# A change to a kernel

A Trainium2 kernel in Tile for eight cores. Each change is traced through the code before it is run; then its result is given, and at the end why.

## The inputs

From the reference program:

~~~python
D_MODEL = 1024
BATCH = 1
SEQ = 1024
DEPTH = 1
GRID_W = 64
CTX_LEN = 256
HEAD_DIM = 64
NA_HEADS = 8
NA_WIDTH = NA_HEADS * HEAD_DIM
NA_WIN_H = 8
NA_WIN_W = 16
HY_WIDTH = D_MODEL // 2
HY_ORDER = 2
HY_SHORT = 3
HY_EMB = 33
HY_BANDS = (HY_EMB - 1) // 2
HY_FFN = 64
HY_FAST_DECAY = 0.3
HY_SLOW_DECAY = 1.5
HY_TARGET = 1e-2
HY_FILTER_SCALE = 0.008
HY_PROJ = (HY_ORDER + 1) * HY_WIDTH
FFN_HIDDEN = -(-(8 * D_MODEL) // (3 * 256)) * 256
N_MOD = 6
ROPE_THETA = 10000.0
RMS_EPS = 1e-6
NEG_INF = -1e30
IN_SPLITS = (NA_WIDTH, 2 * NA_WIDTH, 3 * NA_WIDTH, 3 * NA_WIDTH + HY_WIDTH,
             3 * NA_WIDTH + 2 * HY_WIDTH, 3 * NA_WIDTH + HY_PROJ, 3 * NA_WIDTH + HY_PROJ + D_MODEL)
IN_WIDTH = 3 * NA_WIDTH + HY_PROJ + 2 * D_MODEL
kernel_name = 'hybrid_na_hyena_dit_block'
_drawn_inputs = setup_float32
def setup_float32(seed: int = 0) -> dict:
    key = jax.random.key(0)
    ks = jax.random.split(key, 32)
    f32 = jnp.float32
    def nrm(k, shape, scale):
        return jax.random.normal(k, shape, f32) * scale
    return {
        'x': nrm(ks[0], (BATCH, SEQ, D_MODEL), 1.0),
        'c': nrm(ks[1], (BATCH, D_MODEL), 1.0),
        'ctx': nrm(ks[2], (BATCH, CTX_LEN, D_MODEL), 1.0),
        'c_ctx': nrm(ks[3], (D_MODEL,), 1.0),
        'w_ada': nrm(ks[4], (DEPTH, D_MODEL, N_MOD * D_MODEL), D_MODEL ** -0.5),
        'b_ada': nrm(ks[5], (DEPTH, N_MOD * D_MODEL), 0.02),
        'norm1_g': 1.0 + nrm(ks[6], (DEPTH, D_MODEL), 0.02),
        'norm2_g': 1.0 + nrm(ks[7], (DEPTH, D_MODEL), 0.02),
        'w_in': nrm(ks[8], (DEPTH, D_MODEL, IN_WIDTH), D_MODEL ** -0.5),
        'na_rpb': nrm(ks[9], (DEPTH, NA_HEADS, 2 * NA_WIN_H - 1, 2 * NA_WIN_W - 1), 0.1),
        'hy_conv_w': nrm(ks[10], (DEPTH, HY_SHORT, HY_PROJ), HY_SHORT ** -0.5),
        'hy_conv_b': nrm(ks[11], (DEPTH, HY_PROJ), 0.02),
        'hy_ffn_w1': nrm(ks[12], (DEPTH, HY_EMB, HY_FFN), HY_EMB ** -0.5),
        'hy_ffn_b1': nrm(ks[13], (DEPTH, HY_FFN), 0.1),
        'hy_ffn_w2': nrm(ks[14], (DEPTH, HY_FFN, HY_FFN), HY_FFN ** -0.5),
        'hy_ffn_b2': nrm(ks[15], (DEPTH, HY_FFN), 0.1),
        'hy_sin_freq': 1.0 + nrm(ks[16], (DEPTH, HY_FFN), 0.05),
        'hy_ffn_w3': nrm(ks[17], (DEPTH, HY_FFN, 2 * HY_ORDER * HY_WIDTH), HY_FILTER_SCALE),
        'hy_bias': nrm(ks[18], (DEPTH, HY_ORDER, HY_WIDTH), 0.2),
        'w_na_o': nrm(ks[19], (DEPTH, NA_WIDTH, D_MODEL), NA_WIDTH ** -0.5),
        'w_hy_o': nrm(ks[20], (DEPTH, HY_WIDTH, D_MODEL), HY_WIDTH ** -0.5),
        'w_out': nrm(ks[21], (DEPTH, D_MODEL, D_MODEL), D_MODEL ** -0.5),
        'ffn_w1': nrm(ks[22], (DEPTH, D_MODEL, FFN_HIDDEN), D_MODEL ** -0.5),
        'ffn_w3': nrm(ks[23], (DEPTH, D_MODEL, FFN_HIDDEN), D_MODEL ** -0.5),
        'ffn_w2': nrm(ks[24], (DEPTH, FFN_HIDDEN, D_MODEL), FFN_HIDDEN ** -0.5),
        'final_g': 1.0 + nrm(ks[25], (D_MODEL,), 0.02),
    }
def setup_float32(seed=0):
    import zlib
    import numpy as np
    out = dict(_drawn_inputs(seed))
    spreads = {}
    factors = {'norm1_g': 3.081, 'norm2_g': 6.051, 'na_rpb': 8.0, 'final_g': 2.835}
    for name, (base, spread) in spreads.items():
        noise = np.random.default_rng([zlib.crc32(name.encode()), seed]).standard_normal(out[name].shape)
        drawn = base * np.exp(spread * noise) if base else spread * noise
        out[name] = __import__('jax').numpy.asarray(drawn.astype(out[name].dtype))
    for name, factor in factors.items():
        out[name] = (out[name] * factor).astype(out[name].dtype)
    return out
def setup_inputs():
    return {k: jnp.asarray(v).astype(jnp.bfloat16) for k, v in setup_float32(0).items()}
~~~

## The kernel

This version passes the check below. Parts that the changes do not touch are left out, as marked.

~~~python
import math
import numpy as np
import ml_dtypes
import concourse.bass as bass
from concourse.libnrt import PhysicalAddress, get_dma_mask_from_physical, logical_to_physical_core_id
from concourse import mybir
F32 = mybir.dt.float32
BF = mybir.dt.bfloat16
ACT = mybir.ActivationFunctionType
ALU = mybir.AluOpType
AX = mybir.AxisListType
NEG = -1e30
GROUPS = [list(range(8))]
COLWIN = (0, 8, 24, 32)
def input_shard_spec():
    return {
        "na_rpb": (None, ("core_a", "core_b", "hbm"), None, None),
        "hy_bias": (None, None, ("core_a", "core_b", "hbm")),
        "w_ada": (None, None, ("core_a", "core_b", "hbm")),
        "b_ada": (None, ("core_a", "core_b", "hbm")),
    }
def _bf(a):
    return np.ascontiguousarray(np.asarray(a, np.float32)).astype(ml_dtypes.bfloat16)
def _constants():
    out = {}
    ident = np.eye(128, dtype=np.float32)
    selqI = np.zeros((128, 64), np.float32)
    selqP = np.zeros((128, 64), np.float32)
    selkI = np.zeros((128, 64), np.float32)
# ... lines 30 to 42 left out
    rows, cols = t // 64, t % 64
# ... lines 44 to 58 left out
    L = 1024
    tl = np.linspace(0.0, 1.0, L)
    w = 2.0 * math.pi * np.arange(L) / L
    bands = np.linspace(1e-4, 15, 16)
    z = np.concatenate([tl[:, None], np.cos(bands * w[:, None]), np.sin(-bands * w[:, None])], 1)
    zf = z.T.astype(np.float32)
    zh = zf.astype(ml_dtypes.bfloat16).astype(np.float32)
    out["z"] = _bf(np.concatenate([zh, zf - zh], 0))
    mn, mx = math.log(1e-2) / 1.5, math.log(1e-2) / 0.3
    deltas = np.abs(np.linspace(mn, mx, 512))
    decay = np.exp(-tl[:, None] * deltas) / 1024.0
    p = np.arange(128)[:, None]
    tile = np.arange(8)[None, :]
    tt = 256 * (tile % 4) + 2 * p + tile // 4
    out["decay"] = np.ascontiguousarray(decay[tt]).astype(np.float32)
    s = np.arange(512)
    f = np.arange(512)
    we = np.pi / 2048 * np.outer(2 * s, 2 * f + 1)
    wo = np.pi / 2048 * np.outer(2 * s + 1, 2 * f + 1)
    def blk(m):
        return m.reshape(4, 128, 512).transpose(1, 0, 2)
    ff = np.stack([blk(np.cos(we)), blk(np.sin(we)), blk(np.cos(wo)), blk(np.sin(wo))], 1)
    out["ff"] = _bf(ff.reshape(128, 4 * 4 * 512))
    fi = np.stack([blk(np.cos(we).T), blk(np.sin(we).T)], 1)
    out["fi"] = _bf(fi.reshape(128, 2 * 4 * 512))
    return out
def kernel(tc, ins, outs):
    nc = tc.nc
    out = outs[0]
    C = {k: nc.inline_tensor(v, name="cst_" + k) for k, v in _constants().items()}
    pid = nc.sync.partition_id()
    from contextlib import ExitStack
    W = {k: ins[k] for k in ins}
    w_in = W["w_in"][0].rearrange("(k p) n -> p k n", p=128)
    w_ada = W["w_ada"][0].rearrange("(k p) n -> p k n", p=128)
    es = ExitStack()
    per = es.enter_context(tc.sbuf_pool(name="per", bufs=1))
    wt = es.enter_context(tc.sbuf_pool(name="wt", bufs=15))
    def wslot(shape, name, dt=BF):
        return wt.tile(shape, dt, name=name, tag="w")
    dr = es.enter_context(tc.tile_pool(name="dr", bufs=1, space=bass.MemoryType.DRAM))
    def P(shape, dt, name, pool=per, **k):
        return pool.tile(shape, dt, name=name, **k)
    s1 = ExitStack()
    sL0 = ExitStack()
    sA = sL0.enter_context(tc.sbuf_pool(name="sE", bufs=1))
    sel = P([128, 384], BF, "sel")
    nc.sync.dma_start(out=sel[:], in_=C["sel"][:, :])
    ident = sel[:, 0:128]
    selqI, selqP = sel[:, 128:192], sel[:, 192:256]
    selkI, selkP = sel[:, 256:320], sel[:, 320:384]
    crow = P([16, 128], BF, "crow")
    nc.scalar.dma_start(out=crow[0:8, :], in_=W["c"][0].rearrange("(k p) -> k p", p=128))
    nc.scalar.dma_start(out=crow[8:16, :], in_=W["c_ctx"].rearrange("(k p) -> k p", p=128))
    t1d = dr.tile([64, 736], BF, name="t1d")
    nc.gpsimd.dma_start(out=t1d[:], in_=C["neg"][:, :])
    wads = []
    for h in range(2):
        wads.append(wslot([128, 4, 768], "wad"))
        nc.sync.dma_start(out=wads[h][:], in_=w_ada[:, 4 * h:4 * h + 4, :])
    frow = P([3, 128], BF, "frow")
    for i, nm in enumerate(("hy_sin_freq", "hy_ffn_b1", "hy_ffn_b2")):
        nc.gpsimd.dma_start(out=frow[i:i + 1, :].rearrange("a (g c) -> a g c", g=2), in_=W[nm][0:1, :].unsqueeze(1).to_broadcast([1, 2, 64]))
    zt = P([66, 1024], BF, "zt", sA)
    nc.scalar.dma_start(out=zt[:], in_=C["z"][:, :])
    def dup(ap, n):
        return bass.AP(ap.tensor, ap.offset, [[0, n]] + [list(a) for a in ap.ap])
    w1b = P([66, 64], BF, "w1b", sA)
    nc.scalar.dma_start(out=w1b[:], in_=dup(W["hy_ffn_w1"][0], 2))
    w2b = P([128, 64], BF, "w2b", sA)
    nc.scalar.dma_start(out=w2b[:], in_=dup(W["hy_ffn_w2"][0], 2))
    w3b = P([128, 4, 64], BF, "w3b", sA)
    w3d = W["hy_ffn_w3"][0].rearrange("h (a c) -> h a c", a=4)
    for g in range(2):
        nc.sync.dma_start(out=w3b[64 * g:64 * g + 64], in_=w3d[:, :, bass.ds(pid * 64, 64)])
    hyb = P([1, 128], BF, "hyb", sA)
    nc.scalar.dma_start(out=hyb[:], in_=W["hy_bias"].rearrange("a b c -> a (b c)"))
    decay = P([128, 8, 64], F32, "decay", sA)
    nc.sync.dma_start(out=decay[:], in_=C["decay"][:, :, bass.ds(pid * 64, 64)])
    bad = P([12, 128], BF, "bad")
    nc.scalar.dma_start(out=bad[:], in_=dup(W["b_ada"][0].rearrange("(b p) -> b p", p=128), 2))
    rows = P([25, 128], BF, "rows")
    nc.gpsimd.dma_start(out=rows[0:8, :], in_=W["norm1_g"][0].rearrange("(k p) -> k p", p=128))
    nc.gpsimd.dma_start(out=rows[8:16, :], in_=W["norm2_g"][0].rearrange("(k p) -> k p", p=128))
    cw9 = W["hy_conv_w"][0].rearrange("j (g n) -> (j g) n", g=3)
    for g in range(2):
        nc.sync.dma_start(out=rows[16:25, 64 * g:64 * g + 64], in_=cw9[:, bass.ds(pid * 64, 64)])
    mh = P([128, 1], F32, "mh")
    nc.vector.memset(mh[:], -0.5)
    psS = s1.enter_context(tc.psum_pool(name="psS", bufs=2))
    psM = s1.enter_context(tc.psum_pool(name="psM", bufs=4))
    def M(shape=(128, 512), dt=F32, name="M", tag="M"):
        return psM.tile(list(shape), dt, name=name, tag=tag)
# ... lines 152 to 154 left out
    for h in range(4):
        if h % 2 == 0:
            xh = wslot([128, 4, 1024], "xh")
        nc.sync.dma_start(out=xh[:, 2 * (h % 2):2 * (h % 2) + 2], in_=xd[:, 2 * h:2 * h + 2])
        xt += [xh[:, 2 * (h % 2) + i] for i in range(2)]
    wqk = wslot([128, 8, 6, 64], "wqk")
    wv = w_in[:, :, 0:3072].rearrange("p k (s n) -> p k s n", s=6)
    for s in range(6):
        nc.sync.dma_start(out=wqk[:, :, s, :], in_=wv[:, :, s, bass.ds(pid * 64, 64)])
    ffs = []
    for g in range(2):
        t_ = wslot([128, 2, 4, 512], "ff")
        nc.sync.dma_start(out=t_[:], in_=C["ff"][:, 4096 * g:4096 * g + 4096].rearrange("p (a b n) -> p a b n", a=2, b=4))
        ffs.append(t_)
    ff = [ffs[0][:, 0], ffs[0][:, 1], ffs[1][:, 0], ffs[1][:, 1]]
    rope = wslot([128, 2048], "rope", F32)
    nc.sync.dma_start(out=rope[:], in_=C["rope"][:, :])
    call = wslot([128, 2, 1024], "call")
    nc.sync.dma_start(out=call[:], in_=W["ctx"][0].rearrange("(t p) d -> p t d", p=128))
    ctxt = [call[:, T] for T in range(2)]
    xo = P([128, 1024], BF, "xo")
    nc.sync.dma_start(out=xo[:], in_=W["x"][0][bass.ds(pid * 128, 128), :])
    cbb = P([128, 192], BF, "cbb")
    cbv = W["hy_conv_b"][0:1, :].rearrange("a (g n) -> a g n", g=3)
    nc.sync.dma_start(out=cbb[:].rearrange("p (g c) -> p g c", g=3), in_=cbv[0][:, bass.ds(pid * 64, 64)].partition_broadcast(128))
    q_aug = P([80, 1024], BF, "q_aug")
    k_aug = P([80, 1024], BF, "k_aug")
    nc.sync.dma_start(out=q_aug[64:80, :], in_=C["aug"][:, 0:1024])
    nc.sync.dma_start(out=k_aug[64:80, :], in_=C["aug"][:, 1024:2048])
    rpb = W["na_rpb"]
    assert len(rpb.shape) == 4
    rp = rpb[:, :, :, :]
    for c_lo, c_hi in ((0, 8), (8, 16), (16, 32), (32, 48), (48, 57), (57, 64)):
# ... lines 188 to 191 left out
        if mid:
            for sub in range(c_lo, c_hi, 16):
                pass
        src = bass.AP(rp.tensor, rp.offset + st - c_lo + 15, [[31, 15], [0 if mid else -1, n], [1, 16]])
        dst = bass.AP(t1d.tensor, c_lo * 736 + 4 * 32 + st - c0, [[32, 15], [737 if mid else 736, n], [1, 16]])
        nc.gpsimd.dma_start(out=dst, in_=src)
    Bt = P([128, 8, 384], BF, "Bt")
    fi = wslot([128, 2, 4, 512], "fi")
    nc.sync.dma_start(out=fi[:], in_=C["fi"][:, :].rearrange("p (a b n) -> p a b n", a=2, b=4))
    for half in range(2):
        for b in range(4):
            d0 = 4 if half == 0 else 0
            src = bass.AP(t1d.tensor, 16 * b * 736 + d0 * 32, [[32, 8], [736, 16], [1, 384]])
            nc.sync.dma_start(out=Bt[:, half * 4 + b, :], in_=src)
    idf = P([128, 128], F32, "idf")
    nc.vector.tensor_copy(idf[:], ident)
    pc0 = M([128, 16], BF)
    nc.tensor.transpose(pc0[:, 0:16], crow[:], ident[0:16, 0:16])
    sil = P([128, 16], F32, "sil")
    nc.scalar.activation(sil[:], pc0[:, 0:16], ACT.Silu)
    silq = P([128, 8, 2, 2], BF, "silq")
    sv = sil[:].rearrange("p (v k) -> p k v", v=2)
    nc.vector.tensor_copy(silq[:, :, 0, :], sv)
    nc.vector.tensor_tensor(out=silq[:, :, 1, :], in0=sv, in1=silq[:, :, 0, :], op=ALU.subtract)
    pm = M([128, 6, 4])
    for b in range(6):
        for k in range(8):
            nc.tensor.matmul(pm[:, b, :], wads[k // 4][:, k % 4, 128 * b:128 * b + 128], silq[:, k].rearrange("p h v -> p (h v)"), start=(k == 0), stop=(k == 7))
    mlo = P([128, 6, 2], F32, "mlo")
    nc.vector.tensor_copy(mlo[:], pm[:, :, 2:4])
    mcol = P([128, 2, 6], F32, "mcol")
    nc.vector.tensor_tensor(out=mcol[:].rearrange("p v b -> p b v"), in0=pm[:, :, 0:2], in1=mlo[:], op=ALU.add)
    pmr = M([12, 128])
    nc.tensor.transpose(pmr[:, 0:128], mcol[:].rearrange("p v b -> p (v b)"), idf[:])
    mr = P([12, 128], F32, "mr")
    nc.vector.tensor_tensor(out=mr[:], in0=pmr[:, 0:128], in1=bad[:], op=ALU.add)
    mg = P([12, 8, 128], F32, "mg")
    with tc.collective(replica_groups=GROUPS, shared_outs=[mg[:]], sems=1) as cc:
        inc = cc.remote_dma_broadcast_einops(mg[:], mr[:], remote_sem=cc.sems[0], repeat="R p f -> S p R f")
        cc.wait_inc(cc.sems[0], inc, acquire=[mg[:]])
    pt = M([128, 28], BF)
    vec = P([128, 28], F32, "vec")
    nc.tensor.transpose(pt[:, 0:3], frow[:], ident[0:3, 0:3])
    nc.vector.tensor_copy(vec[:, 25:28], pt[:, 0:3])
    pt2 = M([128, 25], BF)
    nc.tensor.transpose(pt2[:, 0:25], rows[:], ident[0:25, 0:25])
    nc.vector.tensor_copy(vec[:, 0:25], pt2[:, 0:25])
    frq = P([128, 3], F32, "frq", sA)
    I2P = 1.0 / (2 * math.pi)
    nc.vector.tensor_scalar(frq[:, 0:1], vec[:, 25:26], I2P, None, ALU.mult)
    for i in range(2):
        nc.vector.tensor_tensor(out=frq[:, 1 + i:2 + i], in0=frq[:, 0:1], in1=vec[:, 26 + i:27 + i], op=ALU.mult)
    MAGIC = 12582912.0
    SC = 6.283185
    def sin_layer(ps, i, name):
        u = P([128, 512], F32, "su", sA)
        nc.vector.tensor_scalar(u[:], ps[:, 0:512], frq[:, 0:1], frq[:, 1 + i:2 + i], ALU.mult, ALU.add)
        r = P([128, 512], F32, "sr", sA)
        nc.vector.tensor_scalar(r[:], u[:], MAGIC, MAGIC, ALU.add, ALU.subtract)
        nc.vector.tensor_tensor(out=u[:], in0=u[:], in1=r[:], op=ALU.subtract)
        h = P([128, 512], BF, name, sA)
        nc.scalar.activation(h[:], u[:], ACT.Sin, scale=SC)
        return h
    p1 = M()
    for g in range(2):
        nc.tensor.matmul(p1[64 * g:64 * g + 64, :], w1b[:], zt[:, 512 * g:512 * g + 512], start=True, stop=True)
    hid1 = sin_layer(p1, 0, "hid1")
    p2 = M()
    for g in range(2):
        gs = slice(64 * g, 64 * g + 64)
        nc.tensor.matmul(p2[gs, :], w2b[gs, :], hid1[gs, :], start=True, stop=True)
    hid2 = sin_layer(p2, 1, "hid2")
    hd = P([128, 8, 4, 64], BF, "hd", sA)
    for tl in range(8):
        par, b = tl // 4, tl % 4
        hf = b // 2
        lo = 256 * (b % 2)
        lhs = hid2[64 * hf:64 * hf + 64, lo:lo + 256].rearrange("h (p two) -> h p two", two=2)[:, :, par]
        ph = M([128, 256])
        nc.tensor.matmul(ph[:, 0:256], lhs, w3b[64 * hf:64 * hf + 64].rearrange("h a c -> h (a c)"), start=True, stop=True)
        nc.vector.tensor_tensor(
            out=hd[:, tl], in0=ph[:, 0:256].rearrange("p (a c) -> p a c", a=4),
            in1=decay[:, tl, :].unsqueeze(1).to_broadcast([128, 4, 64]), op=ALU.mult)
    nc.vector.memset(hd[0:1, 0, 2:4, :], 0.0)
    hybs = P([1, 128], F32, "hybs", sA)
    nc.vector.tensor_scalar(hybs[:], hyb[:], 1.0 / 1024, None, ALU.mult)
    nc.vector.tensor_tensor(out=hd[0:1, 0, 0:2, :], in0=hd[0:1, 0, 0:2, :], in1=hybs[:].rearrange("p (a c) -> p a c", a=2), op=ALU.add)
    hs = P([128, 8, 128], BF, "hs", sA)
    hm = P([128, 8, 128], BF, "hm", sA)
    hdv = hd[:].rearrange("p t (d a) c -> p t d (a c)", d=2)
    nc.vector.tensor_tensor(out=hs[:], in0=hdv[:, :, 0, :], in1=hdv[:, :, 1, :], op=ALU.add)
    nc.vector.tensor_tensor(out=hm[:], in0=hdv[:, :, 0, :], in1=hdv[:, :, 1, :], op=ALU.subtract)
    def norm_tile(x_, i):
        ss = sA.tile([128, 1], F32, name="ss", tag="ss", bufs=4)
        xn = sA.tile([128, 1024], BF, name="xn", tag="xn", bufs=6)
        if i % 2 == 0:
            nc.scalar.activation(xn[:], x_, ACT.Square, accum_out=ss[:])
        else:
            nc.vector.scalar_tensor_tensor(xn[:], x_, 1.0, x_, ALU.mult, ALU.mult, accum_out=ss[:])
        ms = sA.tile([128, 1], F32, name="ms", tag="ms", bufs=4)
        nc.vector.tensor_scalar(ms[:], ss[:], 1.0 / 1024, 1e-6, ALU.mult, ALU.add)
        rs = sA.tile([128, 1], F32, name="rs", tag="rs", bufs=4)
        nc.gpsimd.tensor_tensor(out=rs[:], in0=ms[:], in1=mh[:], op=ALU.pow)
        nc.vector.tensor_scalar(xn[:], x_, rs[:], None, ALU.mult)
        return xn
    hTs = [wslot([128, 8, 512], "hT") for _ in range(2)]
    for h in range(2):
        xns = [norm_tile(xt[4 * h + T], T) for T in range(4)]
        for k in range(8):
            pT = M([128, 4, 128], BF)
            for i in range(4):
                nc.tensor.transpose(pT[:, i, :], xns[i][:, 128 * k:128 * k + 128], ident)
            if k % 2 == 0:
                nc.scalar.copy(hTs[h][:, k, :], pT[:].rearrange("p a b -> p (a b)"))
            else:
                nc.vector.tensor_copy(hTs[h][:, k, :], pT[:].rearrange("p a b -> p (a b)"))
    pmc = M([128, 8, 12])
    for r in range(8):
        nc.tensor.transpose(pmc[:, r, :], mg[:, r, :], idf[0:12, 0:12])
    modc = P([128, 2, 48], F32, "modc")
    nc.vector.tensor_copy(modc[:].rearrange("p v (i b) -> p i v b", b=6), pmc[:].rearrange("p i (v b) -> p i v b", v=2))
    g1v = vec[:, 0:8]
    aS = P([128, 2, 8], F32, "aS")
    for v in range(2):
        nc.vector.scalar_tensor_tensor(aS[:, v, :], modc[:, v, 8:16], 1.0, g1v, ALU.add, ALU.mult)
    a2 = P([128, 8], F32, "a2")
    nc.vector.scalar_tensor_tensor(a2[:], modc[:, 0, 32:40], 1.0, vec[:, 8:16], ALU.add, ALU.mult)
    modd = modc[:, 0, 16:48].rearrange("p (m k) -> p m k", m=4)
    shb = P([128, 8, 2], BF, "shb")
    nc.vector.tensor_copy(shb[:, :, 0], modc[:, 0, 0:8])
    nc.vector.tensor_tensor(out=shb[:, :, 1], in0=modc[:, 0, 0:8], in1=shb[:, :, 0], op=ALU.subtract)
    wq0 = wqk[:].rearrange("p k s c -> p k (s c)")
    wqs = wslot([128, 8, 384], "wqs")
# ... lines 325 to 334 left out
    nc.vector.tensor_scalar(pbc[:, 3:4], pbc[:, 0:1], 0.125, None, ALU.mult)
    def mod_transpose(xn_list, dst, v):
        n = len(xn_list)
        for k in range(8):
            pT = M([128, n, 128], BF)
            for i in range(n):
                nc.tensor.transpose(pT[:, i, :], xn_list[i][:, 128 * k:128 * k + 128], ident)
            i_ = pT[:].rearrange("p a b -> p (a b)")
            if k % 2 == 0:
                nc.scalar.activation(dst[:, k, :], i_, ACT.Identity, bias=modc[:, v, k:k + 1], scale=aS[:, v, k:k + 1])
            else:
                nc.vector.tensor_scalar(dst[:, k, :], i_, aS[:, v, k:k + 1], modc[:, v, k:k + 1], ALU.mult, ALU.add)
    gw = []
    for g in range(4):
        t_ = wslot([128, 8, 512], "gw")
        nc.sync.dma_start(out=t_[:], in_=w_in[:, :, 3072 + 512 * g:3584 + 512 * g])
        gw.append(t_)
    wo = []
    for g in range(2):
        t_ = wslot([128, 8, 512], "wo")
        nc.sync.dma_start(out=t_[0:64], in_=W["w_na_o"][0].rearrange("(h p) n -> p h n", p=64)[:, :, 512 * g:512 * g + 512])
        nc.sync.dma_start(out=t_[64:128], in_=W["w_hy_o"][0].rearrange("(h p) n -> p h n", p=64)[:, :, 512 * g:512 * g + 512])
        wo.append(t_)
    wout = []
    for g in range(2):
        t_ = wslot([128, 8, 512], "wout")
        nc.sync.dma_start(out=t_[:], in_=W["w_out"][0].rearrange("(k p) n -> p k n", p=128)[:, :, 512 * g:512 * g + 512])
        wout.append(t_)
    qraw = P([64, 1024], BF, "qraw")
    qkc = P([128, 1024], BF, "qkc")
    qks = P([128, 1024], BF, "qks")
    upB = P([128, 1032], BF, "upB")
    upC = P([128, 1032], BF, "upC")
    for u_ in (upB, upC):
        nc.gpsimd.memset(u_[:, 0:1], 0.0)
        nc.gpsimd.memset(u_[:, 1025:1032], 0.0)
    for n in range(2):
        tk = slice(512 * n, 512 * n + 512)
        for grp in (1, 2, 0):
# ... lines 374 to 376 left out
            if grp == 1:
                nc.scalar.activation(upB[:, 1 + 512 * n:513 + 512 * n], pp[:], ACT.Identity, bias=pbc[:, 1:2])
            elif grp == 2:
                nc.vector.tensor_scalar(upC[:, 1 + 512 * n:513 + 512 * n], pp[:], pbc[:, 2:3], None, ALU.add)
            else:
                nc.scalar.activation(qraw[:, tk].rearrange("d (b r c) -> d r b c", b=4, r=8), pp[0:64, :].rearrange("d (r b c) -> d r b c", b=4, r=8)[:, ::-1], ACT.Identity, bias=pbc[0:64, 3:4], scale=0.125)
                nc.vector.scalar_tensor_tensor(qkc[:, tk], pp[:], pbc[:, 0:1], rope[:, 512 * n:512 * n + 512], ALU.add, ALU.mult)
                nc.vector.scalar_tensor_tensor(qks[:, tk], pp[:], pbc[:, 0:1], rope[:, 1024 + 512 * n:1536 + 512 * n], ALU.add, ALU.mult)
    cns = [norm_tile(ctxt[T], T) for T in range(2)]
    hcT = P([128, 8, 256], BF, "hcT")
    mod_transpose(cns, hcT, 1)
    hTo = P([128, 8, 128], BF, "hTo")
    mod_transpose([norm_tile(xo[:], 1)], hTo, 0)
    KK = P([128, 2, 2, 2, 4, 64], BF, "KK")
    for j in range(4):
        pk = M([128, 4, 128])
        for kind, src in enumerate((hs, hm, hs, hm)):
            par = kind // 2
            for b in range(4):
                nc.tensor.matmul(pk[:, kind, :], ff[kind][:, b, 128 * j:128 * j + 128], src[:, par * 4 + b, :], start=(b == 0), stop=(b == 3))
        od = sA.tile([128, 2, 128], F32, name="kod", tag="kod", bufs=2)
        nc.scalar.copy(od[:], pk[:, 2:4, :])
        for o in range(2):
            ev = pk[:, 0:2, 64 * o:64 * o + 64]
            ov = od[:, :, 64 * o:64 * o + 64]
            nc.vector.tensor_tensor(out=KK[:, o, :, 0, j, :], in0=ev, in1=ov, op=ALU.add)
            nc.vector.tensor_tensor(out=KK[:, o, :, 1, j, :], in0=ev, in1=ov, op=ALU.subtract)
    sL0.close()
    sA = s1.enter_context(tc.sbuf_pool(name="sL", bufs=1, reuse_waits="tile"))
    wq = wq0
    dH = P([128, 3, 64], BF, "dH", sA)
# ... lines 408 to 414 left out
    zX = P([128, 8, 128], BF, "zX", sA)
    def taps(u_, b, par, j):
        s_ = 256 * b + par + j
        return u_[:, s_:s_ + 256].rearrange("c (p two) -> c p two", two=2)[:, :, 0]
    pC = M([128, 8, 64])
    for tl in range(8):
# ... lines 421 to 423 left out
    for par in range(2):
# ... lines 425 to 458 left out
    def long_conv(zin, o, name):
        U = P([128, 2, 2, 4, 64], BF, "U", sA)
# ... lines 461 to 473 left out
        PC = P([128, 2, 2, 256], BF, "PC", sA)
        PS = P([128, 2, 2, 256], BF, "PS", sA)
# ... lines 476 to 478 left out
        Y = P([128, 2, 2, 256], BF, "Y", sA)
        nc.vector.tensor_tensor(out=Y[:, :, 0, :], in0=PC[:, :, 0, :], in1=PS[:, :, 1, :], op=ALU.subtract)
        nc.vector.tensor_tensor(out=Y[:, :, 1, :], in0=PS[:, :, 0, :], in1=PC[:, :, 1, :], op=ALU.add)
        Z = P([128, 2, 2, 4, 64], BF, "Z", sA)
# ... lines 483 to 485 left out
        py = M([128, 8, 64])
        for par in range(2):
# ... lines 488 to 495 left out
    py = long_conv(lambda tl: zH[:, tl, :], 0, "0")
# ... lines 497 to 499 left out
    def attn_tile(tile_):
        half, cb = tile_ // 4, tile_ % 4
        def qv(t_, n):
            return t_[0:n, 128 * tile_:128 * tile_ + 128]
        S = psS.tile([128, 1024], F32, name="S", tag="S")
        kv = k_aug[:, :].rearrange("d (r c) -> d r c", c=64)[:, 4 * half:4 * half + 12, COLWIN[cb]:COLWIN[cb] + 32]
        nc.tensor.matmul(S[:, 0:384], qv(q_aug, 80), kv, start=True, stop=False)
        nc.tensor.matmul(S[:, 0:384], ident, Bt[:, tile_, :], start=False, stop=True)
        nc.tensor.matmul(S[:, 384:512], qv(qraw, 64), kc[:, 0:128], start=True, stop=True)
        nc.tensor.matmul(S[:, 512:640], qv(qraw, 64), kc[:, 128:256], start=True, stop=True)
        nm = sA.tile([128, 1], F32, name="nm", tag="nm", bufs=3)
        nc.vector.tensor_reduce(out=nm[:], in_=S[:, 0:640], axis=AX.X, op=ALU.max, negate=True)
        Pt = sA.tile([128, 640], BF, name="Pt", tag="Pt", bufs=2)
        sm = sA.tile([128, 1], F32, name="sm", tag="sm", bufs=3)
        nc.scalar.activation(Pt[:], S[:, 0:640], ACT.Exp, bias=nm[:], accum_out=sm[:])
        ri = sA.tile([128, 1], F32, name="ri", tag="ri", bufs=3)
        nc.vector.reciprocal(ri[:], sm[:])
        nc.vector.tensor_scalar(Pt[:], Pt[:], ri[:], None, ALU.mult)
        pT = M([128, 5, 128], BF)
        for i in range(5):
            nc.tensor.transpose(pT[:, i, :], Pt[:, 128 * i:128 * i + 128], ident)
        PT = sA.tile([128, 5, 128], BF, name="PT", tag="PT", bufs=2)
        if tile_ % 2:
            nc.vector.tensor_copy(PT[:], pT[:])
        else:
            nc.scalar.copy(PT[:], pT[:])
        po = M([64, 128])
        for i in range(5):
            lhs = Vw[:, cb * 4 + half + i, :] if i < 3 else vc[:, i - 3, :]
            nc.tensor.matmul(po[:, 0:128], lhs, PT[:, i, :], start=(i == 0), stop=(i == 4))
        dst = yT[:, 0, :].rearrange("d (r c) -> d r c", c=64)[:, 8 * half:8 * half + 8, 16 * cb:16 * cb + 16]
        nc.scalar.copy(dst, po[:, 0:128].rearrange("d (r c) -> d r c", c=16)[:, ::-1])
    for tile_ in range(8):
        attn_tile(tile_)
    yR = P([128, 8, 128], BF, "yR")
    yv = yT[:].rearrange("d a (s t) -> d a s t", s=8)
    with tc.collective(replica_groups=GROUPS, shared_outs=[yR[:]], sems=1) as cc:
        inc = cc.remote_dma_broadcast_einops(yR[0:64], yv[:, 0], remote_sem=cc.sems[0], rearrange="R P S F -> S P R F")
        cc.wait_inc(cc.sems[0], inc, acquire=[yR[0:64]])
    py = long_conv(lambda tl: z1[:, tl, :], 1, "1")
    yh = P([128, 8, 64], BF, "yh", sA)
    nc.vector.tensor_tensor(out=yh[:], in0=py[:], in1=zX[:, :, 64:128], op=ALU.mult)
    pyt = M([64, 8, 128], BF)
    for tl in range(8):
        nc.tensor.transpose(pyt[:, tl, :], yh[:, tl, :], ident)
    yhv = yT[:, 1, :].rearrange("d (b p two) -> d two b p", two=2, p=128)
    for par in range(2):
        eng = nc.vector.tensor_copy if par else nc.scalar.copy
        eng(yhv[:, par], pyt[:, 4 * par:4 * par + 4, :])
    with tc.collective(replica_groups=GROUPS, shared_outs=[yR[:]], sems=1) as cc:
        inc = cc.remote_dma_broadcast_einops(yR[64:128], yv[:, 1], remote_sem=cc.sems[0], rearrange="R P S F -> S P R F")
        cc.wait_inc(cc.sems[0], inc, acquire=[yR[64:128]])
    xoT = P([128, 8, 128], BF, "xoT")
    px = M([128, 8, 128], BF)
    for k in range(8):
        nc.tensor.transpose(px[:, k, :], xo[:, 128 * k:128 * k + 128], ident)
    nc.vector.tensor_copy(xoT[:], px[:])
    sg = P([128, 16, 128], BF, "sg")
    for g in range(4):
# ... lines 559 to 562 left out
        th = sA.tile([128, 4, 128], BF, name="th", tag="th", bufs=2)
        nc.scalar.activation(th[:], pg[:], ACT.Tanh, scale=0.5)
        nc.vector.tensor_scalar(sg[:, 4 * g:4 * g + 4, :], th[:], 0.5, 0.5, ALU.mult, ALU.add)
    s1.close()
    s2 = ExitStack()
    sB = s2.enter_context(tc.sbuf_pool(name="sB", bufs=1, reuse_waits="tile"))
    psB = s2.enter_context(tc.psum_pool(name="psB", bufs=8))
    def B(shape=(128, 512), dt=F32, name="B"):
        return psB.tile(list(shape), dt, name=name, tag="B")
    w1c, w3c, w2c = [], [], []
    ffn_slot = wslot
    w1d = W["ffn_w1"][0].rearrange("(k p) n -> p k n", p=128)
    w3d_ = W["ffn_w3"][0].rearrange("(k p) n -> p k n", p=128)
    for g in range(6):
        n = 512 if g < 5 else 256
        for lst, d in ((w1c, w1d), (w3c, w3d_)):
            t_ = ffn_slot([128, 8, n], "wf")
            nc.sync.dma_start(out=t_[:], in_=d[:, :, 512 * g:512 * g + n])
            lst.append(t_)
    w2d = W["ffn_w2"][0].rearrange("(k p) n -> p k n", p=128)
    for g in range(6):
        n = 4 if g < 5 else 2
        t_ = ffn_slot([128, n, 1024], "w2")
        nc.sync.dma_start(out=t_[:], in_=w2d[:, 4 * g:4 * g + n, :])
        w2c.append(t_)
    fg = P([128, 1024], BF, "fg", sB)
    nc.gpsimd.dma_start(out=fg[:], in_=W["final_g"][:].unsqueeze(0).partition_broadcast(128))
    mT = P([128, 8, 128], BF, "mT", sB)
    for g in range(2):
# ... lines 592 to 598 left out
        ma = sB.tile([128, 4, 128], BF, name="ma", tag="ma", bufs=2)
        mb = sB.tile([128, 4, 128], BF, name="mb", tag="mb", bufs=2)
# ... lines 601 to 616 left out
    for c in range(8):
        nc.tensor.matmul(pst[:, 0:1], sq[:, c, :], oneb[:], start=(c == 0), stop=(c == 7))
    def rstd_of(ps, name):
        ms = P([128, 1], F32, name + "m", sB)
        nc.vector.tensor_scalar(ms[:], ps[:, 0:1], 1.0 / 1024, 1e-6, ALU.mult, ALU.add)
        rs = P([128, 1], F32, name + "r", sB)
        nc.gpsimd.tensor_tensor(out=rs[:], in0=ms[:], in1=mh[:], op=ALU.pow)
        return rs
# ... lines 625 to 640 left out
    for g in range(6):
# ... lines 642 to 648 left out
        sl_ = sB.tile([128, 4, 128], BF, name="sl", tag="sl", bufs=2)
# ... lines 650 to 671 left out
    with tc.collective(replica_groups=GROUPS, shared_outs=[ev[0][:], ev[1][:]], sems=1) as cc:
        for arm in tc.SwitchCoreId([mybir.EngineType.Pool], n=256):
# ... lines 674 to 679 left out
            else:
                cc.wait_entry_barrier(synchronizes=[])
                tot = 0
                for r in range(1, 8):
                    src = logical_to_physical_core_id(arm.logical + r, arm.node_id_4)
                    tot += get_dma_mask_from_physical(src, arm.pa.phys).bit_count()
                cc.wait_inc(cc.sems[0], tot, acquire=[ev[0][:], ev[1][:]])
    od_ = out[0].rearrange("(r p) d -> p r d", p=128)
    nc.scalar.dma_start(out=od_[:, 0, :], in_=y[:])
# ... lines 689 to 693 left out
~~~

## The check

Each version is built for the chip and then run in the instruction-level simulator with its race detector on. The run must end, and the outputs must be finite and agree with the reference within bounds. A version can fail by a data race, a semaphore race, a deadlock, NaN or inf, wrong values, a read of memory that it has not written, or a refusal by the build. The simulator fills memory that was never written with NaN and refuses most reads of bytes that still belong to an earlier tile. Tile gives a tile its slot at its first write; tiles of one tag take their slots in the order in which the code first writes them, while other ready work may be reordered; a deadlock over slots is found when the kernel is built.

## Change 1, to the kernel above

~~~diff
--- before.py
+++ after.py
@@ -10,6 +10,8 @@
 ALU = mybir.AluOpType
 AX = mybir.AxisListType
 NEG = -1e30
+NRING = 15
+NR2 = 4
 GROUPS = [list(range(8))]
 COLWIN = (0, 8, 24, 32)
 def input_shard_spec():
@@ -70,7 +72,7 @@
     p = np.arange(128)[:, None]
     tile = np.arange(8)[None, :]
     tt = 256 * (tile % 4) + 2 * p + tile // 4
-    out["decay"] = np.ascontiguousarray(decay[tt]).astype(np.float32)
+    out["decay"] = np.ascontiguousarray(decay[tt].reshape(128, 8, 8, 64).transpose(2, 0, 1, 3)).reshape(8, 128, 512).astype(np.float32)
     s = np.arange(512)
     f = np.arange(512)
     we = np.pi / 2048 * np.outer(2 * s, 2 * f + 1)
@@ -92,8 +94,10 @@
     w_in = W["w_in"][0].rearrange("(k p) n -> p k n", p=128)
     w_ada = W["w_ada"][0].rearrange("(k p) n -> p k n", p=128)
     es = ExitStack()
+    s1p = ExitStack()
     per = es.enter_context(tc.sbuf_pool(name="per", bufs=1))
-    wt = es.enter_context(tc.sbuf_pool(name="wt", bufs=15))
+    wt = es.enter_context(tc.sbuf_pool(name="wt", bufs=NRING))
+    ps1 = s1p.enter_context(tc.sbuf_pool(name="ps1", bufs=1))
     def wslot(shape, name, dt=BF):
         return wt.tile(shape, dt, name=name, tag="w")
     dr = es.enter_context(tc.tile_pool(name="dr", bufs=1, space=bass.MemoryType.DRAM))
@@ -107,18 +111,9 @@
     ident = sel[:, 0:128]
     selqI, selqP = sel[:, 128:192], sel[:, 192:256]
     selkI, selkP = sel[:, 256:320], sel[:, 320:384]
-    crow = P([16, 128], BF, "crow")
+    crow = P([16, 128], BF, "crow", ps1)
     nc.scalar.dma_start(out=crow[0:8, :], in_=W["c"][0].rearrange("(k p) -> k p", p=128))
     nc.scalar.dma_start(out=crow[8:16, :], in_=W["c_ctx"].rearrange("(k p) -> k p", p=128))
-    t1d = dr.tile([64, 736], BF, name="t1d")
-    nc.gpsimd.dma_start(out=t1d[:], in_=C["neg"][:, :])
-    wads = []
-    for h in range(2):
-        wads.append(wslot([128, 4, 768], "wad"))
-        nc.sync.dma_start(out=wads[h][:], in_=w_ada[:, 4 * h:4 * h + 4, :])
-    frow = P([3, 128], BF, "frow")
-    for i, nm in enumerate(("hy_sin_freq", "hy_ffn_b1", "hy_ffn_b2")):
-        nc.gpsimd.dma_start(out=frow[i:i + 1, :].rearrange("a (g c) -> a g c", g=2), in_=W[nm][0:1, :].unsqueeze(1).to_broadcast([1, 2, 64]))
     zt = P([66, 1024], BF, "zt", sA)
     nc.scalar.dma_start(out=zt[:], in_=C["z"][:, :])
     def dup(ap, n):
@@ -127,17 +122,18 @@
     nc.scalar.dma_start(out=w1b[:], in_=dup(W["hy_ffn_w1"][0], 2))
     w2b = P([128, 64], BF, "w2b", sA)
     nc.scalar.dma_start(out=w2b[:], in_=dup(W["hy_ffn_w2"][0], 2))
-    w3b = P([128, 4, 64], BF, "w3b", sA)
-    w3d = W["hy_ffn_w3"][0].rearrange("h (a c) -> h a c", a=4)
-    for g in range(2):
-        nc.sync.dma_start(out=w3b[64 * g:64 * g + 64], in_=w3d[:, :, bass.ds(pid * 64, 64)])
-    hyb = P([1, 128], BF, "hyb", sA)
-    nc.scalar.dma_start(out=hyb[:], in_=W["hy_bias"].rearrange("a b c -> a (b c)"))
-    decay = P([128, 8, 64], F32, "decay", sA)
-    nc.sync.dma_start(out=decay[:], in_=C["decay"][:, :, bass.ds(pid * 64, 64)])
-    bad = P([12, 128], BF, "bad")
+    t1d = dr.tile([64, 736], BF, name="t1d")
+    nc.gpsimd.dma_start(out=t1d[:], in_=C["neg"][:, :])
+    frow = P([3, 128], BF, "frow", ps1)
+    for i, nm in enumerate(("hy_sin_freq", "hy_ffn_b1", "hy_ffn_b2")):
+        nc.gpsimd.dma_start(out=frow[i:i + 1, :].rearrange("a (g c) -> a g c", g=2), in_=W[nm][0:1, :].unsqueeze(1).to_broadcast([1, 2, 64]))
+    wads = []
+    for h in range(2):
+        wads.append(wslot([128, 4, 768], "wad"))
+        nc.sync.dma_start(out=wads[h][:], in_=w_ada[:, 4 * h:4 * h + 4, :])
+    bad = P([12, 128], BF, "bad", ps1)
     nc.scalar.dma_start(out=bad[:], in_=dup(W["b_ada"][0].rearrange("(b p) -> b p", p=128), 2))
-    rows = P([25, 128], BF, "rows")
+    rows = P([25, 128], BF, "rows", ps1)
     nc.gpsimd.dma_start(out=rows[0:8, :], in_=W["norm1_g"][0].rearrange("(k p) -> k p", p=128))
     nc.gpsimd.dma_start(out=rows[8:16, :], in_=W["norm2_g"][0].rearrange("(k p) -> k p", p=128))
     cw9 = W["hy_conv_w"][0].rearrange("j (g n) -> (j g) n", g=3)
@@ -157,6 +153,14 @@
             xh = wslot([128, 4, 1024], "xh")
         nc.sync.dma_start(out=xh[:, 2 * (h % 2):2 * (h % 2) + 2], in_=xd[:, 2 * h:2 * h + 2])
         xt += [xh[:, 2 * (h % 2) + i] for i in range(2)]
+    w3b = P([128, 4, 64], BF, "w3b", sA)
+    w3d = W["hy_ffn_w3"][0].rearrange("h (a c) -> h a c", a=4)
+    for g in range(2):
+        nc.sync.dma_start(out=w3b[64 * g:64 * g + 64], in_=w3d[:, :, bass.ds(pid * 64, 64)])
+    hyb = P([1, 128], BF, "hyb", sA)
+    nc.scalar.dma_start(out=hyb[:], in_=W["hy_bias"].rearrange("a b c -> a (b c)"))
+    decay = P([128, 8, 64], F32, "decay", sA)
+    nc.sync.dma_start(out=decay[:].rearrange("p a c -> p (a c)"), in_=C["decay"][:, :, :][bass.ds(pid, 1)][0])
     wqk = wslot([128, 8, 6, 64], "wqk")
     wv = w_in[:, :, 0:3072].rearrange("p k (s n) -> p k s n", s=6)
     for s in range(6):
@@ -174,11 +178,11 @@
     ctxt = [call[:, T] for T in range(2)]
     xo = P([128, 1024], BF, "xo")
     nc.sync.dma_start(out=xo[:], in_=W["x"][0][bass.ds(pid * 128, 128), :])
-    cbb = P([128, 192], BF, "cbb")
+    cbb = P([128, 192], BF, "cbb", ps1)
     cbv = W["hy_conv_b"][0:1, :].rearrange("a (g n) -> a g n", g=3)
     nc.sync.dma_start(out=cbb[:].rearrange("p (g c) -> p g c", g=3), in_=cbv[0][:, bass.ds(pid * 64, 64)].partition_broadcast(128))
-    q_aug = P([80, 1024], BF, "q_aug")
-    k_aug = P([80, 1024], BF, "k_aug")
+    q_aug = P([80, 1024], BF, "q_aug", ps1)
+    k_aug = P([80, 1024], BF, "k_aug", ps1)
     nc.sync.dma_start(out=q_aug[64:80, :], in_=C["aug"][:, 0:1024])
     nc.sync.dma_start(out=k_aug[64:80, :], in_=C["aug"][:, 1024:2048])
     rpb = W["na_rpb"]
@@ -195,7 +199,7 @@
         src = bass.AP(rp.tensor, rp.offset + st - c_lo + 15, [[31, 15], [0 if mid else -1, n], [1, 16]])
         dst = bass.AP(t1d.tensor, c_lo * 736 + 4 * 32 + st - c0, [[32, 15], [737 if mid else 736, n], [1, 16]])
         nc.gpsimd.dma_start(out=dst, in_=src)
-    Bt = P([128, 8, 384], BF, "Bt")
+    Bt = P([128, 8, 384], BF, "Bt", ps1)
     fi = wslot([128, 2, 4, 512], "fi")
     nc.sync.dma_start(out=fi[:], in_=C["fi"][:, :].rearrange("p (a b n) -> p a b n", a=2, b=4))
     for half in range(2):
@@ -213,29 +217,10 @@
     sv = sil[:].rearrange("p (v k) -> p k v", v=2)
     nc.vector.tensor_copy(silq[:, :, 0, :], sv)
     nc.vector.tensor_tensor(out=silq[:, :, 1, :], in0=sv, in1=silq[:, :, 0, :], op=ALU.subtract)
-    pm = M([128, 6, 4])
-    for b in range(6):
-        for k in range(8):
-            nc.tensor.matmul(pm[:, b, :], wads[k // 4][:, k % 4, 128 * b:128 * b + 128], silq[:, k].rearrange("p h v -> p (h v)"), start=(k == 0), stop=(k == 7))
-    mlo = P([128, 6, 2], F32, "mlo")
-    nc.vector.tensor_copy(mlo[:], pm[:, :, 2:4])
-    mcol = P([128, 2, 6], F32, "mcol")
-    nc.vector.tensor_tensor(out=mcol[:].rearrange("p v b -> p b v"), in0=pm[:, :, 0:2], in1=mlo[:], op=ALU.add)
-    pmr = M([12, 128])
-    nc.tensor.transpose(pmr[:, 0:128], mcol[:].rearrange("p v b -> p (v b)"), idf[:])
-    mr = P([12, 128], F32, "mr")
-    nc.vector.tensor_tensor(out=mr[:], in0=pmr[:, 0:128], in1=bad[:], op=ALU.add)
-    mg = P([12, 8, 128], F32, "mg")
-    with tc.collective(replica_groups=GROUPS, shared_outs=[mg[:]], sems=1) as cc:
-        inc = cc.remote_dma_broadcast_einops(mg[:], mr[:], remote_sem=cc.sems[0], repeat="R p f -> S p R f")
-        cc.wait_inc(cc.sems[0], inc, acquire=[mg[:]])
     pt = M([128, 28], BF)
     vec = P([128, 28], F32, "vec")
     nc.tensor.transpose(pt[:, 0:3], frow[:], ident[0:3, 0:3])
     nc.vector.tensor_copy(vec[:, 25:28], pt[:, 0:3])
-    pt2 = M([128, 25], BF)
-    nc.tensor.transpose(pt2[:, 0:25], rows[:], ident[0:25, 0:25])
-    nc.vector.tensor_copy(vec[:, 0:25], pt2[:, 0:25])
     frq = P([128, 3], F32, "frq", sA)
     I2P = 1.0 / (2 * math.pi)
     nc.vector.tensor_scalar(frq[:, 0:1], vec[:, 25:26], I2P, None, ALU.mult)
@@ -261,30 +246,29 @@
         gs = slice(64 * g, 64 * g + 64)
         nc.tensor.matmul(p2[gs, :], w2b[gs, :], hid1[gs, :], start=True, stop=True)
     hid2 = sin_layer(p2, 1, "hid2")
-    hd = P([128, 8, 4, 64], BF, "hd", sA)
-    for tl in range(8):
-        par, b = tl // 4, tl % 4
-        hf = b // 2
-        lo = 256 * (b % 2)
-        lhs = hid2[64 * hf:64 * hf + 64, lo:lo + 256].rearrange("h (p two) -> h p two", two=2)[:, :, par]
-        ph = M([128, 256])
-        nc.tensor.matmul(ph[:, 0:256], lhs, w3b[64 * hf:64 * hf + 64].rearrange("h a c -> h (a c)"), start=True, stop=True)
-        nc.vector.tensor_tensor(
-            out=hd[:, tl], in0=ph[:, 0:256].rearrange("p (a c) -> p a c", a=4),
-            in1=decay[:, tl, :].unsqueeze(1).to_broadcast([128, 4, 64]), op=ALU.mult)
-    nc.vector.memset(hd[0:1, 0, 2:4, :], 0.0)
-    hybs = P([1, 128], F32, "hybs", sA)
-    nc.vector.tensor_scalar(hybs[:], hyb[:], 1.0 / 1024, None, ALU.mult)
-    nc.vector.tensor_tensor(out=hd[0:1, 0, 0:2, :], in0=hd[0:1, 0, 0:2, :], in1=hybs[:].rearrange("p (a c) -> p a c", a=2), op=ALU.add)
-    hs = P([128, 8, 128], BF, "hs", sA)
-    hm = P([128, 8, 128], BF, "hm", sA)
-    hdv = hd[:].rearrange("p t (d a) c -> p t d (a c)", d=2)
-    nc.vector.tensor_tensor(out=hs[:], in0=hdv[:, :, 0, :], in1=hdv[:, :, 1, :], op=ALU.add)
-    nc.vector.tensor_tensor(out=hm[:], in0=hdv[:, :, 0, :], in1=hdv[:, :, 1, :], op=ALU.subtract)
+    pm = M([128, 6, 4])
+    for b in range(6):
+        for k in range(8):
+            nc.tensor.matmul(pm[:, b, :], wads[k // 4][:, k % 4, 128 * b:128 * b + 128], silq[:, k].rearrange("p h v -> p (h v)"), start=(k == 0), stop=(k == 7))
+    mlo = P([128, 6, 2], F32, "mlo")
+    nc.vector.tensor_copy(mlo[:], pm[:, :, 2:4])
+    mcol = P([128, 2, 6], F32, "mcol")
+    nc.vector.tensor_tensor(out=mcol[:].rearrange("p v b -> p b v"), in0=pm[:, :, 0:2], in1=mlo[:], op=ALU.add)
+    pmr = M([12, 128])
+    nc.tensor.transpose(pmr[:, 0:128], mcol[:].rearrange("p v b -> p (v b)"), idf[:])
+    mr = P([12, 128], F32, "mr", ps1)
+    nc.vector.tensor_tensor(out=mr[:], in0=pmr[:, 0:128], in1=bad[:], op=ALU.add)
+    mg = P([12, 8, 128], F32, "mg", ps1)
+    with tc.collective(replica_groups=GROUPS, shared_outs=[mg[:]], sems=1) as cc:
+        inc = cc.remote_dma_broadcast_einops(mg[:], mr[:], remote_sem=cc.sems[0], repeat="R p f -> S p R f")
+        cc.wait_inc(cc.sems[0], inc, acquire=[mg[:]])
+    pt2 = M([128, 25], BF)
+    nc.tensor.transpose(pt2[:, 0:25], rows[:], ident[0:25, 0:25])
+    nc.vector.tensor_copy(vec[:, 0:25], pt2[:, 0:25])
     def norm_tile(x_, i):
         ss = sA.tile([128, 1], F32, name="ss", tag="ss", bufs=4)
         xn = sA.tile([128, 1024], BF, name="xn", tag="xn", bufs=6)
-        if i % 2 == 0:
+        if i % 4 != 3:
             nc.scalar.activation(xn[:], x_, ACT.Square, accum_out=ss[:])
         else:
             nc.vector.scalar_tensor_tensor(xn[:], x_, 1.0, x_, ALU.mult, ALU.mult, accum_out=ss[:])
@@ -305,6 +289,26 @@
                 nc.scalar.copy(hTs[h][:, k, :], pT[:].rearrange("p a b -> p (a b)"))
             else:
                 nc.vector.tensor_copy(hTs[h][:, k, :], pT[:].rearrange("p a b -> p (a b)"))
+    hd = P([128, 8, 4, 64], BF, "hd", sA)
+    for tl in range(8):
+        par, b = tl // 4, tl % 4
+        hf = b // 2
+        lo = 256 * (b % 2)
+        lhs = hid2[64 * hf:64 * hf + 64, lo:lo + 256].rearrange("h (p two) -> h p two", two=2)[:, :, par]
+        ph = M([128, 256])
+        nc.tensor.matmul(ph[:, 0:256], lhs, w3b[64 * hf:64 * hf + 64].rearrange("h a c -> h (a c)"), start=True, stop=True)
+        nc.vector.tensor_tensor(
+            out=hd[:, tl], in0=ph[:, 0:256].rearrange("p (a c) -> p a c", a=4),
+            in1=decay[:, tl, :].unsqueeze(1).to_broadcast([128, 4, 64]), op=ALU.mult)
+    nc.vector.memset(hd[0:1, 0, 2:4, :], 0.0)
+    hybs = P([1, 128], F32, "hybs", sA)
+    nc.vector.tensor_scalar(hybs[:], hyb[:], 1.0 / 1024, None, ALU.mult)
+    nc.vector.tensor_tensor(out=hd[0:1, 0, 0:2, :], in0=hd[0:1, 0, 0:2, :], in1=hybs[:].rearrange("p (a c) -> p a c", a=2), op=ALU.add)
+    hs = P([128, 8, 128], BF, "hs", sA)
+    hm = P([128, 8, 128], BF, "hm", sA)
+    hdv = hd[:].rearrange("p t (d a) c -> p t d (a c)", d=2)
+    nc.gpsimd.tensor_tensor(out=hs[:], in0=hdv[:, :, 0, :], in1=hdv[:, :, 1, :], op=ALU.add)
+    nc.gpsimd.tensor_tensor(out=hm[:], in0=hdv[:, :, 0, :], in1=hdv[:, :, 1, :], op=ALU.subtract)
     pmc = M([128, 8, 12])
     for r in range(8):
         nc.tensor.transpose(pmc[:, r, :], mg[:, r, :], idf[0:12, 0:12])
@@ -360,11 +364,11 @@
         t_ = wslot([128, 8, 512], "wout")
         nc.sync.dma_start(out=t_[:], in_=W["w_out"][0].rearrange("(k p) n -> p k n", p=128)[:, :, 512 * g:512 * g + 512])
         wout.append(t_)
-    qraw = P([64, 1024], BF, "qraw")
-    qkc = P([128, 1024], BF, "qkc")
-    qks = P([128, 1024], BF, "qks")
-    upB = P([128, 1032], BF, "upB")
-    upC = P([128, 1032], BF, "upC")
+    qraw = P([64, 1024], BF, "qraw", ps1)
+    qkc = P([128, 1024], BF, "qkc", ps1)
+    qks = P([128, 1024], BF, "qks", ps1)
+    upB = P([128, 1032], BF, "upB", ps1)
+    upC = P([128, 1032], BF, "upC", ps1)
     for u_ in (upB, upC):
         nc.gpsimd.memset(u_[:, 0:1], 0.0)
         nc.gpsimd.memset(u_[:, 1025:1032], 0.0)
@@ -382,12 +386,17 @@
                 nc.scalar.activation(qraw[:, tk].rearrange("d (b r c) -> d r b c", b=4, r=8), pp[0:64, :].rearrange("d (r b c) -> d r b c", b=4, r=8)[:, ::-1], ACT.Identity, bias=pbc[0:64, 3:4], scale=0.125)
                 nc.vector.scalar_tensor_tensor(qkc[:, tk], pp[:], pbc[:, 0:1], rope[:, 512 * n:512 * n + 512], ALU.add, ALU.mult)
                 nc.vector.scalar_tensor_tensor(qks[:, tk], pp[:], pbc[:, 0:1], rope[:, 1024 + 512 * n:1536 + 512 * n], ALU.add, ALU.mult)
+    warm = psS.tile([128, 1024], F32, name="warm", tag="S")
+    for i in range(90):
+        nc.tensor.matmul(warm[:, 0:384], ident, sel[:], start=True, stop=True)
+    yR = P([128, 8, 128], BF, "yR")
+    nc.vector.tensor_copy(yR[:, 0, 0:1], qkc[:, 1023:1024])
     cns = [norm_tile(ctxt[T], T) for T in range(2)]
-    hcT = P([128, 8, 256], BF, "hcT")
+    hcT = P([128, 8, 256], BF, "hcT", ps1)
     mod_transpose(cns, hcT, 1)
     hTo = P([128, 8, 128], BF, "hTo")
     mod_transpose([norm_tile(xo[:], 1)], hTo, 0)
-    KK = P([128, 2, 2, 2, 4, 64], BF, "KK")
+    KK = P([128, 2, 2, 2, 4, 64], BF, "KK", ps1)
     for j in range(4):
         pk = M([128, 4, 128])
         for kind, src in enumerate((hs, hm, hs, hm)):
@@ -531,7 +540,6 @@
         nc.scalar.copy(dst, po[:, 0:128].rearrange("d (r c) -> d r c", c=16)[:, ::-1])
     for tile_ in range(8):
         attn_tile(tile_)
-    yR = P([128, 8, 128], BF, "yR")
     yv = yT[:].rearrange("d a (s t) -> d a s t", s=8)
     with tc.collective(replica_groups=GROUPS, shared_outs=[yR[:]], sems=1) as cc:
         inc = cc.remote_dma_broadcast_einops(yR[0:64], yv[:, 0], remote_sem=cc.sems[0], rearrange="R P S F -> S P R F")
@@ -564,13 +572,20 @@
         nc.scalar.activation(th[:], pg[:], ACT.Tanh, scale=0.5)
         nc.vector.tensor_scalar(sg[:, 4 * g:4 * g + 4, :], th[:], 0.5, 0.5, ALU.mult, ALU.add)
     s1.close()
+    s1p.close()
     s2 = ExitStack()
     sB = s2.enter_context(tc.sbuf_pool(name="sB", bufs=1, reuse_waits="tile"))
     psB = s2.enter_context(tc.psum_pool(name="psB", bufs=8))
     def B(shape=(128, 512), dt=F32, name="B"):
         return psB.tile(list(shape), dt, name=name, tag="B")
     w1c, w3c, w2c = [], [], []
-    ffn_slot = wslot
+    wt2 = s2.enter_context(tc.sbuf_pool(name="wt2", bufs=NR2, reuse_waits="tile"))
+    nsl = [0]
+    def ffn_slot(shape, name):
+        nsl[0] += 1
+        if 6 < nsl[0] <= 6 + NR2:
+            return wt2.tile(shape, BF, name=name, tag="w2")
+        return wslot(shape, name)
     w1d = W["ffn_w1"][0].rearrange("(k p) n -> p k n", p=128)
     w3d_ = W["ffn_w3"][0].rearrange("(k p) n -> p k n", p=128)
     for g in range(6):
~~~

### Trace

**Step 1. Hunks in order.**
- Constants `NRING = 15`, `NR2 = 4`.
- `out["decay"]` becomes (8, 128, 512), one block per core.
- Pool `ps1` (stack `s1p`) opens above `per` and `wt`, below `sE`.
- `crow`, `frow`, `bad`, `rows`, `cbb`, `q_aug`, `k_aug`, `Bt`, `mr`, `mg`, `qraw`, `qkc`, `qks`, `upB`, `upC`, `hcT`, `KK` move from `per` to `ps1`.
- Loads of `t1d`, `frow` and `wads` move later; `w3b`, `hyb` and `decay` move behind the `xh` loads. `decay` gets a new source index.
- The `pm`/`mr`/`mg` block and `pt2` move behind `hid2`.
- `norm_tile` picks ScalarE for `i % 4 != 3`.
- The `hd`/`hs`/`hm` block moves behind `hTs`; `hs` and `hm` move to GpSimd.
- A new `warm` tile, tag "S", takes 90 matmuls; an early one-column write goes to `yR`.
- `s1p.close()` follows `s1.close()`; pool `wt2` takes FFN requests 7 to 10.

**Step 2. Does the new decay layout give each core the same numbers?**
`decay[tt]` is [128, 8, 512]. `reshape(128, 8, 8, 64)` gives (p, tile, core, c), and `transpose(2, 0, 1, 3)` gives (core, p, tile, c). The final reshape joins tile and c into 512. The load takes `[bass.ds(pid, 1)][0]`, a [128, 512] fp32 block, into `decay[:].rearrange("p a c -> p (a c)")`, 8 × 64 = 512. For core 3, tile 5, c 10, the element is old column 3·64 + 10 = 202, which the old `bass.ds(pid * 64, 64)` gave. The values match, and both sides are fp32, so no cast enters an HWDGE load.

**Step 3. Does a moved read precede its writer?**
`dup` is defined before `w1b` and still before `bad`. The `t1d` fill precedes the `na_rpb` copies into it and the `Bt` loads, all on one DRAM tile. `pt` reads `frow`, filled by three DMAs above. `frq` reads `vec[:, 25:28]`, which the copy from `pt` writes before it. `pt2` fills `vec[:, 0:25]` later, ahead of `g1v` and `a2`. `pm` needs `wads` and `silq`, both already written. `pmc` reads `mg` after the collective's `cc.wait_inc(..., acquire=[mg[:]])`, and `idf` is earlier. `w3b`, `hyb` and `decay` are all loaded before the `hd` loop. Every name has its writer first.

**Step 4. Do the moved blocks upset single-slot or rotating tiles?**
`su` and `sr` are reused between the two `sin_layer` calls, but `hid1` and `hid2` have their own names. `hid2` now lives through the norms; nothing rewrites it, and `sE` closes only after `KK`. PSUM tag M has four slots: `pc0`, `pt`, `p1`, `p2`, `pm`, `pmr`, `pt2`, then the `pT` tiles and `ph`. Each has its evacuating copy in the code before the fifth tile after it: `pm`, for example, is read by `mlo` and `mcol` before `pmr` is written. `xn` has six slots; half 0 takes 1 to 4, half 1 takes 5, 6, 1, 2. Reusing 1 and 2 needs half 0's transposes, which do not depend on half 1. No slot cycle arises.

**Step 5. Are the new engine choices legal?**
`nc.gpsimd.tensor_tensor(out=hs[:], in0=hdv..., ...)` reads and writes SBUF bf16 on 128 partitions. The Trainium skill's PSUM page bars GpSimd from PSUM only, and none is used. Partition 0 of `hd` is patched by VectorE first; that is a tracked cross-engine dependency. Both operations read `hd`, not each other, so the warning about consecutive Pool instructions does not apply. The two SBUF inputs start at partition 0. For `norm_tile`, T = 0, 1, 2 use ACT `Square` with `accum_out`; T = 3 uses VectorE. `norm_tile(xo[:], 1)` now goes to ACT, and `ss` is written on either branch.

Could Pool block itself? It meets the `mg` exchange, then the `pow` operations, then `hs`/`hm`. `mr` needs `wads`, `silq`, `bad` and `idf`; none comes from those later Pool operations. No wait points backwards.

**Step 6. The warm matmuls.**
`warm` is [128, 1024] fp32, two banks, tag "S" with two slots. psS holds 4 banks and psM 4, so 8 as before. The matmul is stationary `ident` [128,128], moving `sel[:]` [128,384], output 384 columns = 1536 B, inside one bank. All 90, the first, a middle one and the last, use `start=True` over the same bytes on one engine. Nothing reads `warm`. The first `attn_tile` can take the other slot, and the second can take this slot after TensorE writes that end in program order. Its own `start=True` matmul overwrites. No NaN comes out of it.

**Step 7. The early `yR` write.**
`nc.vector.tensor_copy(yR[:, 0, 0:1], qkc[:, 1023:1024])` needs column 1023 of `qkc`. Trip n = 1, grp 0 writes `qkc[:, 512:1024]` on 128 partitions, so the source is defined. Could it land after a peer's broadcast? The collective declares `shared_outs=[yR[:]]`, so the local write is an earlier tracked access of that tile. The broadcasts then replace [0:64] and [64:128], and both waits acquire them. `yR` stays in `per`, so `s1p.close()` does not take it.

**Step 8. Pool nesting and lifetimes.**
SBUF order is `per`, `wt`, `ps1`, `sE`; `sE` closes, `sL` opens, `s1.close()` drops `sL`, then `s1p.close()` drops `ps1`. That is last in, first out. Printed uses of the moved names end in `long_conv` and `attn_tile`, before the close. The final phase's printed uses are `mh` in `per`, ring and `wt2` tiles, and new `sB` tiles; lines 592 to 671 are partly left out and are not guessed at. New tiles over old `ps1` bytes come from `sB` and `wt2`, both opened with `reuse_waits="tile"`. `mg`'s incoming writes were acquired long before.

**Step 9. Space in the last phase.**
`ps1` holds 4·256 + 384 + 4096 (`q_aug`, `k_aug`) + 6144 + 512 + 4096 + 6144 (`qraw`, `qkc`, `qks`) + 4160 (`upB`, `upC`, each padded to 32 B) + 4096 + 4096 = 34752 B. `wt2` is 4·8192 = 32768 B. Before, those 34752 B stayed reserved in the last phase, so that phase shrinks by 1984 B. The earlier phases hold the same tiles as before.

**Step 10. Does the ring still turn?**
Printed requests before the FFN are `wad`×2, `xh`×2, `wqk`, `ff`×2, `rope`, `call`, `fi`, `hT`×2, `wqs`, `gw`×4, `wo`×2, `wout`×2 = 21, in unchanged order. FFN requests 1 to 6 are ring tiles 22 to 27. Requests 7 to 10 are `w1c[3]`, `w3c[3]`, `w1c[4]`, `w3c[4]`, each [128, 8, 512] = 8192 B, with four slots for four tiles: no rotation. Requests 11 to 18 are ring tiles 28 to 35; tile 35 follows tile 20, `wout[0]`. The old code needed 39, following `w3c[0]`. All 14 now wait only on tiles used by earlier phases or the output projection. The `lst.append(t_)` lines keep the lists' order.

**Step 11. Weighing.**
No fault follows from the printed lines. The remaining doubt lies in left-out final lines and the indexed `decay` source form. The forecast is that the version passes.

Verdict before the run: it passes the check (chance of passing: 80 in 100).

### Result

The version passed the check.

## Why change 1 passed

A near version deadlocked:

~~~text
concourse.bass_interp.DeadlockException: Deadlock detected!
Tile w2_1800 (needed by I-1801, InstDMACopy from kernel.py::601) is waiting for a slot of tag 'w2' (without tag= or offset=, a tile's tag is its name) of pool 'wt2' (bufs=4); all of that tag's slots are held by w2_1792, w2_1794, w2_1796, w2_1798.
If the tiles on a line above must be live at the same time, raise bufs= for their tag or give some of them another tag.
Core 0, ins I-2479, InstMatmult from kernel.py::674 deadlocked waiting for instruction I-1801, InstDMACopy from kernel.py::601 to complete in instruction I-2479
[cut]
~~~

From that version to this one:

~~~diff
--- before.py
+++ after.py
@@ -584,5 +584,5 @@
     def ffn_slot(shape, name):
         nsl[0] += 1
-        if 17 - NR2 < nsl[0]:
+        if 6 < nsl[0] <= 6 + NR2:
             return wt2.tile(shape, BF, name=name, tag="w2")
         return wslot(shape, name)
~~~

The near version broke in the routing of FFN weights into `wt2`. `ffn_slot` gets 18 requests: 12 in the `w1c`/`w3c` loop, then 6 for `w2c`. With `NR2 = 4`, `if 6 < nsl[0] <= 6 + NR2:` sends requests 7 to 10 to `wt2`: `w1c[3]`, `w3c[3]`, `w1c[4]`, `w3c[4]`. Four tiles meet four slots, so none of them waits for another `wt2` tile to be released. The other 14 stay on the 15-slot ring; by the printed requests each follows a tile from before the FFN.

The near version tested `if 17 - NR2 < nsl[0]:`, that is 13 < `nsl[0]`. Requests 14 to 18, the last five `w2` chunks, then shared four slots. The message names the fifth, `w2_1800`, waiting while `w2_1792`, `w2_1794`, `w2_1796` and `w2_1798` hold all slots, and matmul I-2479 waiting for its load I-1801. Likely a held tile still has uses behind that matmul; its loop is left out and the message is cut.

The rule, from the check's statement on slots and the message, is that a slot is reused only after its holder is released. Such a deadlock, found while building, gives no program. The passing run is a simulator result; chip behaviour is not run.

The trace in hindsight. The forecast was right. Step 10 decided it: requests 7 to 10 are four tiles for four slots.

One clause of step 10 is false: "The old code needed 39, following `w3c[0]`". With 21 earlier requests and 15 slots, tile 39 follows tile 24, the third FFN request, `w1c[1]`; `w3c[0]` is tile 23. The slip concerns the old code and does not touch the finding. Step 8 is also wrong to place printed uses of the moved names in `long_conv`: its printed lines name none of them, and only those of `attn_tile` do. Step 4 tests against the fifth tile after each PSUM tile, but with four slots it is the fourth that takes the slot; the printed copies come before that one too.

Step 10's claim about when ring tiles are last used, and step 8's about the last uses of `ps1` tiles, rested partly on left-out lines. The result settles, for the simulator, those two doubts, the indexed `decay` source of step 11 and the early `yR` write of step 7.

To carry over. When a counter routes some tiles of a load sequence into a small extra pool, count the requests that satisfy the condition against that pool's `bufs`. If they exceed it, check whether any holder can be released before anything needs the extra tile.
